# A change to a kernel

A Trainium2 kernel in Tile. Each change is traced through the code before it is run; then its result is given, and at the end why.

## The inputs

From the reference program:

~~~python
D_MODEL = 1024
BATCH = 1
SEQ = 512
DEPTH = 1
N_HEADS = 8
HEAD_DIM = 64
V_DIM = 2 * HEAD_DIM
QK_WIDTH = N_HEADS * 2 * HEAD_DIM
ATTN_WIDTH = N_HEADS * V_DIM
LRU_WIDTH = D_MODEL
LRU_BLOCKS = 8
LRU_BLOCK = LRU_WIDTH // LRU_BLOCKS
CONV_WIDTH = 4
LRU_C = 8.0
D_FF = 4 * D_MODEL
N_BUCKETS = 32
MAX_DISTANCE = 128
Q_BLOCK = 128
EPS = 1e-6
IN_WIDTH = 3 * QK_WIDTH // 2 * 0 + QK_WIDTH + QK_WIDTH + ATTN_WIDTH + 2 * LRU_WIDTH + 2 * D_MODEL
N_NSA_HEADS = 8
N_NSA_KV = 2
NSA_GROUP = N_NSA_HEADS // N_NSA_KV
N_FOX_HEADS = 8
D_NSA = N_NSA_HEADS * HEAD_DIM
D_FOX = N_FOX_HEADS * HEAD_DIM
D_MIX = D_NSA + D_FOX
D_KV = N_NSA_KV * HEAD_DIM
D_PROJ = D_NSA + 6 * D_KV + 3 * N_NSA_HEADS + 3 * D_FOX + N_FOX_HEADS
CMP_BLOCK = 32
CMP_STRIDE = 16
CMP_HIDDEN = 128
SEL_BLOCK = 64
SEL_TOPK = 16
WINDOW = 512
N_EXPERTS = 32
TOP_K = 4
D_FF_2 = D_MODEL
SWIGLU_LIMIT = 7.0
SWIGLU_ALPHA = 1.702
PLE_DIM = 256
NEG = -1e30
FORCED_SCORE = 1e9
_drawn_inputs = setup_inputs
def setup_inputs(seed=0):
    out = dict(first_inputs(seed))
    for name, value in second_inputs(seed + 1).items():
        if name != "x":
            out[name + "_2"] = value
    return out
def setup_inputs(seed=0):
    import zlib
    import numpy as np
    out = dict(_drawn_inputs(seed))
    spreads = {}
    factors = {'lambda_q1': 130.727,
     'b_rg_a': 8.0,
     'b_rg_x': 8.0,
     'ln1_2': 2.77,
     'pe_cmp_k_2': 5.148,
     'gn_nsa_2': 12.923,
     'gn_fox_2': 12.805,
     'b_router_2': 14.208,
     'b_up_2': 37.777,
     'b_down_2': 116.098,
     'ln_ple_2': 200.0,
     'ln_f_2': 22.443,
     'pe_cmp_v_2': 4.031,
     'ln2_2': 4.626}
    for name, (base, spread) in spreads.items():
        noise = np.random.default_rng([zlib.crc32(name.encode()), seed]).standard_normal(out[name].shape)
        drawn = base * np.exp(spread * noise) if base else spread * noise
        out[name] = __import__('jax').numpy.asarray(drawn.astype(out[name].dtype))
    for name, factor in factors.items():
        out[name] = (out[name] * factor).astype(out[name].dtype)
    return out
~~~

## The kernel

This version passes the check below. Parts that the changes do not touch are left out, as marked.

~~~python
import math
from contextlib import ExitStack
from functools import partial
import numpy as np
import concourse.bass as bass
import concourse.tile as tile
from concourse import mybir
from concourse.bass import ds
F32 = mybir.dt.float32
F32R = mybir.dt.float32r
BF = mybir.dt.bfloat16
I32 = mybir.dt.int32
U32 = mybir.dt.uint32
AF = mybir.ActivationFunctionType
OP = mybir.AluOpType
AX = mybir.AxisListType
# ... lines 17 to 21 left out
S, D, TB, KC = 512, 1024, 4, 8
NE, TT = 32, 128
GELU_C = 0.7978845608028654
CST = {"ident": (0, 128), "flip": (128, 128), "before": (256, 128), "ones": (384, 128),
# ... lines 26 to 28 left out
def constants():
    c = np.zeros((128, CSTW), np.float32)
    def put(name, a):
        o, n = CST[name]
        c[:, o:o + n] = np.asarray(a, np.float32).reshape(128, n)
# ... lines 34 to 62 left out
    oh = np.zeros((33, 640), np.float32)
# ... lines 64 to 69 left out
def chunks(w, cols=256):
    k, n = w.shape
    return np.ascontiguousarray(w.reshape(k // 128, 128, n // cols, cols).transpose(2, 1, 0, 3))
def lay_out(inp):
# ... lines 74 to 92 left out
    o["w_down"] = np.concatenate([chunks(a["w_down"][0][q * 1024:(q + 1) * 1024]) for q in range(4)])
    o["relb"] = np.concatenate([a["rel_bias"], np.ones((1, 8), np.float32)])
# ... lines 95 to 99 left out
    cols = [r(kc, 128), r(vc, 128), r(ks, 128), r(kw, 128)] + qn
    for j in range(4):
        cols += [r(qf + 128 * j, 128), r(kf + 128 * j, 128)]
    cols += [r(vs, 128), r(vw, 128), r(vf, 512)]
    o["w_in2"] = chunks(w2[:, np.concatenate(cols)])
    gf = np.zeros((D, 64), np.float32)
# ... lines 106 to 112 left out
    o["pe_c"] = np.concatenate([pair(a["pe_cmp_k_2"][0]), pair(a["pe_cmp_v_2"][0])], 2)
    o["w_out2"] = chunks(a["w_out_2"][0])
    o["w_r"] = chunks(a["w_router_2"][0], 32)[0]
    o["ln2c"] = rows8(a["ln2_2"][0])
    o["b_r"] = a["b_router_2"]
    o["w_up2"] = np.ascontiguousarray(
# ... lines 119 to 125 stand in the diff
    return {k: np.ascontiguousarray(v) for k, v in o.items()}
class K:
    def __init__(self, ctx, tc, a, out, dbg=None):
        self.ctx, self.tc, self.nc, self.a, self.out, self.dbg = ctx, tc, tc.nc, a, out, dbg
    def tap(self, name, ap):
        if self.dbg and name in self.dbg:
            self.nc.sync.dma_start(self.dbg[name], ap)
    def setup(self):
        tc, nc, ctx = self.tc, self.nc, self.ctx
        self.cp = ctx.enter_context(tc.tile_pool(name="cp", bufs=1))
        self.wp = ctx.enter_context(tc.tile_pool(name="wp", bufs=2))
        self.sm = ctx.enter_context(tc.tile_pool(name="sm", bufs=4))
        self.psum = ctx.enter_context(tc.tile_pool(name="ps", bufs=2, space=PSUM))
        self.dr = ctx.enter_context(tc.tile_pool(name="dr", bufs=1, space=DRAM))
        self.c = {}
        for n in ("ident", "nhalf", "flip", "ones"):
            o, w = CST[n]
            t = self.cp.tile([128, w], F32, name="c_" + n)
            nc.scalar.dma_start(t, self.a["cst"][:, o:o + w])
            self.c[n] = t
        self.ident = self.c["ident"]
        self.bigs = ExitStack()
        self.big = self.bigs.enter_context(tc.tile_pool(name="big", bufs=1, side="right"))
    def const(self, pool, n):
        o, w = CST[n]
        t = pool.tile([128, w], F32, name="c_" + n)
        self.nc.scalar.dma_start(t, self.a["cst"][:, o:o + w])
        return t
    def pm(self, name, *dims):
        t = self.psum.tile([128, 512], F32, name=name)[:, :math.prod(dims)]
        if len(dims) == 1:
            return t
        ax = "abcd"[:len(dims)]
        return t.rearrange(f"p ({' '.join(ax)}) -> p {' '.join(ax)}", **dict(zip(ax, dims)))
    def load_w(self, src, to=None):
        nc = self.nc
        raw = self.wp.tile([128, 8, 256], F32, name="raw")
        nc.sync.dma_start(raw, src)
        wh, wl = to or [self.wp.tile([128, 8, 256], F32R, name=n) for n in ("wh", "wl")]
        nc.scalar.activation(wh, raw, AF.Copy)
        nc.vector.tensor_tensor(wl, raw, wh.bitcast(F32), op=OP.subtract)
        return wh, wl
    def rstd(self, ss, width):
        n = ss.shape[1]
        m = self.sm.tile([128, n], F32, name=f"rm{n}")
        self.nc.vector.tensor_scalar(m, ss, 1.0 / width, EPS, op0=OP.mult, op1=OP.add)
        r = self.sm.tile([128, n], F32, name=f"rs{n}")
        self.nc.gpsimd.tensor_tensor(r, m, self.c["nhalf"][:, :n], op=OP.pow)
        return r
    def split(self, hi, lo, src, scale=None):
        nc = self.nc
        if scale is None:
            nc.scalar.activation(hi, src, AF.Copy)
            nc.vector.tensor_tensor(lo, src, hi.bitcast(F32), op=OP.subtract)
        else:
            nc.scalar.activation(hi, src, AF.Copy, scale=scale)
            nc.vector.scalar_tensor_tensor(lo, src, scale, hi.bitcast(F32), op0=OP.mult, op1=OP.subtract)
    def load_4(self, src, extra):
        e = [self.big.tile([128, 2, 8, 256], F32R, name=n) for n in extra]
        return [self.load_w(src[j], (e[j - 2][:, 0], e[j - 2][:, 1]) if j > 1 else None) for j in range(4)]
    def add_rows(self, ws, tb, act, j):
        p = self.pm("mm" if j % 2 else "lg", 256)
        self.n_mode(ws[j], tb, act, p)
        c = slice(j * 256, j * 256 + 256)
        self.nc.vector.tensor_tensor(self.x[:, tb, c], self.x[:, tb, c], p, op=OP.add)
# ... lines 191 to 194 left out
    def t_mode(self, w, m, act, ps, width=128, half=None):
        wh, wl = w
# ... lines 197 to 201 left out
    def n_mode(self, w, tb, act, ps, kc=KC):
        wh, wl = w
        ah, al = act
        c = slice(tb * 128, tb * 128 + 128)
        self.mm3(ps, [x for k in range(kc) for x in
                      ((ah[:, k, c], wh[:, k]), (ah[:, k, c], wl[:, k]), (al[:, k, c], wh[:, k]))])
    def gain(self, pool, i, bufs=1, queue=None):
# ... lines 209 to 212 left out
    def norm_rows(self, x, g, h, tb, segs=1):
        nc = self.nc
        ss = self.sm.tile([128, segs], F32, name="ss")
        w = D // segs
        for s in range(segs):
            c = slice(s * w, s * w + w)
            nc.scalar.activation(h[:, c], x[:, tb, c], AF.Square, accum_out=ss[:, s:s + 1])
        r = self.rstd(ss, w)
        for s in range(segs):
            c = slice(s * w, s * w + w)
            nc.vector.scalar_tensor_tensor(h[:, c], x[:, tb, c], r[:, s:s + 1], g[:, c], op0=OP.mult, op1=OP.mult)
        return r
# ... lines 225 to 247 left out
    def bt(self, n):
        return self.big.tile([128, KC, S], F32R, name=n)
    def xrows(self):
        return self.big.tile([128, TB, D], F32, name="b0")
    def block1(self):
        tc, nc, a = self.tc, self.nc, self.a
        hT = self.bt("b0"), self.bt("b1")
        self.rows, self.vs = {}, {}
        with tc.tile_pool(name="t0", bufs=1) as t0:
# ... lines 257 to 262 left out
                h = t0.tile([128, D], F32, name="hrow", bufs=2)
# ... lines 264 to 266 left out
        with tc.tile_pool(name="tn", bufs=2) as tn:
            self.tn = tn
            with tc.tile_pool(name="tr", bufs=2) as t1:
# ... lines 270 to 273 left out
            with tc.tile_pool(name="ta", bufs=2) as t1:
                self.attention1(t1, hT)
            with tc.tile_pool(name="tm", bufs=1) as tm:
# ... lines 277 to 283 left out
    def bias_table(self, t0):
# ... lines 285 to 295 left out
        oh = t0.tile([33, 640], F32, name="oh", bufs=1)
# ... lines 297 to 305 left out
        ws = [self.load_w(a["w_in"][j])]
# ... lines 307 to 333 left out
        rows, vs, heads = self.rows, self.vs, {}
# ... lines 335 to 350 left out
            bias = t1.tile([128, S], F32, name="bias")
# ... lines 352 to 354 left out
        late = []
# ... lines 356 to 372 left out
        for _ in fill:
# ... lines 374 to 387 left out
        pr = t0.tile([128, 64], F32, name="lprod", bufs=1)
# ... lines 389 to 397 left out
        q, k, bias = head
# ... lines 399 to 423 left out
        at = t1.tile([128, 4, 128], F32, name="at")
# ... lines 425 to 435 left out
        ss = self.sm.tile([128, TB], F32, name="ss4")
        nc.vector.tensor_reduce(ss, o, axis=AX.X, op=OP.add)
# ... lines 438 to 441 left out
        for tb in range(TB):
            nc.tensor.transpose(pt[:, tb], o[:, tb], self.ident)
        self.split(attn[0][:, h], attn[1][:, h], pt.rearrange("p t q -> p (t q)"), scale=gs[:, 2:3])
    def rnn(self, t1, hT):
        nc, a = self.nc, self.a
        rc = self.cp.tile([128, 8, 8], F32, name="rnn_c")
# ... lines 448 to 461 left out
        for j in range(4):
            wx = self.load_w(a["w_in"][12 + j])
            wg = self.load_w(a["w_in"][16 + j])
            for m in range(2):
# ... lines 466 to 475 left out
                for g in range(2):
                    pg = self.pm("lg", S)
# ... lines 478 to 502 left out
    def merge_part(self, j, hT):
        nc, a = self.nc, self.a
        part = self.part_a, self.part_r = self.row().rearrange("p (m t) -> p m t", m=2), [self.column(j % 2) for _ in range(2)]
# ... lines 506 to 515 left out
    def merge1(self, tm, hT):
# ... lines 517 to 533 left out
        for tb in range(TB):
            nc.scalar.dma_start(self.x[:, tb], a["x"][tb * 128:(tb + 1) * 128, :])
        ws = self.load_4(a["w_out"], ("b4", "b5"))
        self.h2 = self.bt("b2"), self.bt("b3")
        for tb in range(TB):
# ... lines 539 to 544 left out
    def mlp1(self, tm):
        nc, a = self.nc, self.a
        g = self.gain(tm, 2)
        for q in range(4):
            up = (self.bt("b4"), self.bt("b5")) if q % 2 == 0 else [tm.tile([128, KC, S], F32R, name=f"mg{i}") for i in range(2)]
            for c in range(4):
# ... lines 551 to 556 left out
                for m in range(2):
# ... lines 558 to 560 left out
                    nc.scalar.activation(r, ps[m], AF.Relu)
                    nc.vector.tensor_mul(r, r, r)
                    self.split(up[0][:, 2 * c + m], up[1][:, 2 * c + m], r)
            wd = a["w_down"][4 * q:4 * q + 4]
            if q < 3:
                for c in range(4):
                    w = self.load_w(wd[c])
                    for tb in range(TB):
                        p = self.pm("mm", 256)
                        self.n_mode(w, tb, up, p)
                        cc = slice(c * 256, c * 256 + 256)
                        nc.vector.tensor_tensor(self.x[:, tb, cc], self.x[:, tb, cc], p, op=OP.add)
                continue
            ws = self.load_4(wd, ("b4", "b5"))
            self.u = self.bt("b2"), self.bt("b3")
            for tb in range(TB):
                for j in range(4):
                    self.add_rows(ws, tb, up, j)
                h = self.row()
                self.norm_rows(self.x, g, h, tb)
                self.to_t(h, tb, *self.u)
    def block2(self):
        tc, a = self.tc, self.a
        self.acc = self.dr.tile([S + TT, D], F32, name="acc")
        self.xs = self.dr.tile([S + TT, D], F32, name="xs")
        with tc.tile_pool(name="t6", bufs=1) as t6:
            mix = self.attention2(t6, self.u)
        self.rts = ExitStack()
        self.rt = self.rts.enter_context(tc.tile_pool(name="rt", bufs=1))
        with tc.tile_pool(name="t7", bufs=1) as t7:
# ... lines 591 to 600 stand in the diff
        nc, a, tc = self.nc, self.a, self.tc
        self.o = o = self.big.tile([128, TB, D], F32, name="b1")
        qks = self.big.tile([128, 6, S], F32, name="b4")
        qn, ksw = [qks[:, i] for i in range(4)], [qks[:, 4 + i] for i in range(2)]
        vvn = self.big.tile([128, TB * D], F32, name="b5")
        vv = vvn[:, 0:TB * 768].rearrange("p (t c) -> p t c", t=TB)
        neg8 = vvn[:8, TB * 768:]
        f0, _ = CST["neg8"]
        nc.scalar.dma_start(neg8, a["cst"][:8, f0:f0 + 1024])
        dist = self.const(t6, "dist")
        qsc = self.const(t6, "qscale")
        off = [0, 128, 384, 768]
        late, heads = [], {}
        def v_chunk(i):
            w = self.load_w(a["w_in2"][8 + i])
            for t2 in range(2):
                p = self.pm("mm", 2, 256)
                for k in range(2):
                    self.n_mode(w, 2 * t2 + k, u, p[:, k])
                    if k == 0:
                        yield
                nc.scalar.activation(vv[:, 2 * t2:2 * t2 + 2, i * 256:i * 256 + 256], p, AF.Copy)
                yield
        def columns(i, done):
            w = self.load_w(a["w_in2"][i])
            for m in range(2):
                p = self.pm("mm", S)
                for half in range(2):
                    self.t_mode(w, m, u, p, half=half)
                    if half == 0:
                        yield
                done(m, p)
                yield
# ... lines 634 to 662 left out
            h = tx.tile([128, D], F32, name="hrow", bufs=2)
# ... lines 664 to 675 left out
        with tc.tile_pool(name="tf", bufs=1) as tf:
            run(v_chunk(1))
            with tc.tile_pool(name="tg", bufs=1) as tg:
# ... lines 679 to 682 left out
            def dense():
                yield from fox_qk(1)
                with tc.tile_pool(name="tk", bufs=1) as tk:
                    pkv = {}
                    yield from columns(0, pkv.__setitem__)
                    two = [fox_qk(2), self.compress(t6, tk, pkv, heads)]
# ... lines 689 to 713 left out
        with tc.tile_pool(name="tc", bufs=1) as tcp:
            self.compressed(t6, tcp, qn, *heads["c"], gate)
        with tc.tile_pool(name="tx", bufs=1) as tx:
            g = self.gain(tx, 6)
            mix = self.bt("b2"), self.bt("b3")
# ... lines 719 to 736 left out
    def map_block(self, tp, qb, q, k, bias, slope, s, pv, v, done, act=0, bank="lg"):
        nc = self.nc
        n = (qb + 1) * 128
        lg = self.pm(bank, S)
# ... lines 741 to 750 left out
        at = tp.tile([128, 4, 128], F32, name="at", bufs=3)
# ... lines 752 to 760 left out
    def gates(self, t6, tg, u):
# ... lines 762 to 764 left out
        wh = tg.tile([128, KC, 64], F32R, name="gfh")
        wl = tg.tile([128, KC, 64], F32R, name="gfl")
# ... lines 767 to 772 left out
        for tb in range(TB):
# ... lines 774 to 785 left out
        for tb in range(TB):
            nc.tensor.transpose(pc[:8, tb], z[:, tb], self.ident)
        ct = t6.tile([8, S], F32, name="ct")
        nc.vector.tensor_tensor_scan(ct, self.c["ones"][:8, 0:1].to_broadcast([8, S]), pc[:8].rearrange("p t q -> p (t q)"), 0.0, OP.mult, OP.add)
        pq = self.pm("tr", 4, 128)
        for tb in range(TB):
# ... lines 792 to 795 left out
    def compress(self, t6, tk, pkv, heads):
# ... lines 797 to 804 left out
        for i, p in sorted(pkv.items()):
            e = tk.tile([128, 16, 2, 31], F32, name="kve")
            for g in range(2):
                for par in range(2):
                    src = p[g * 64:g * 64 + 64, par:S]
                    src = bass.AP(tensor=src.tensor, offset=src.offset, ap=[list(src.ap[0]), [2, 16], [16, 31]])
                    rows = slice(par * 64, par * 64 + 64)
# ... lines 812 to 828 left out
            po = self.pm("lg", S)
# ... lines 830 to 848 left out
    def compressed(self, t6, tc, qn, kc, vc, gate):
# ... lines 850 to 855 left out
        for t2 in range(2):
# ... lines 857 to 861 left out
            lg = self.pm("lg", 2, 4, 2, 32)
            for u in range(2):
                qb = 2 * t2 + u
                for j in range(4):
                    nc.tensor.matmul(lg[:, u, j], qn[j][:, qb * 128:qb * 128 + 128], kc, start=True, stop=True)
            st = tc.tile([128, 16, 32], F32, name="cst")
            sv = st.rearrange("p (u j g) c -> p u j (g c)", u=2, j=4)
            for j in range(4):
                nc.vector.scalar_tensor_tensor(sv[:, :, j], lg[:, :, j].rearrange("p u g c -> p u (g c)"), 2.0 ** -(j + 1),
                                               cb[:, :, j].rearrange("p u g c -> p u (g c)"), op0=OP.mult, op1=OP.add)
            m = self.sm.tile([128, 16], F32, name="cmax")
            nc.vector.tensor_reduce(m, st, axis=AX.X, op=OP.max)
            nc.vector.tensor_tensor(st, st, m[:, :, None].to_broadcast([128, 16, 32]), op=OP.subtract)
            nc.scalar.activation(st, st, AF.Exp)
            s = self.sm.tile([128, 2, 4, 2], F32, name="csum")
            nc.vector.tensor_reduce(s.rearrange("p u j g -> p (u j g)"), st, axis=AX.X, op=OP.add)
# ... lines 878 to 884 left out
            for u in range(2):
                sv = st.rearrange("p (u j g) c -> p u g j c", u=2, j=4)
                rv = s.rearrange("p u j g -> p u g j")
                nc.vector.tensor_tensor(pn[:, u], sv[:, u], rv[:, u, :, :, None].to_broadcast([128, 2, 4, 32]), op=OP.mult)
            pt = self.pm("tr", 4, 128)
            for u in range(2):
                for g in range(2):
                    nc.tensor.transpose(pt[:, 2 * u + g], pn[:, u, g].rearrange("p j c -> p (j c)"), self.ident)
            at = t6.tile([128, 4, 128], F32, name="at", bufs=3)
            nc.scalar.activation(at, pt, AF.Copy)
            for u in range(2):
                po = self.pm("lg", 512)
                for g in range(2):
                    nc.tensor.matmul(po[:, g * 256:g * 256 + 256], at[:, 2 * u + g], vc[g].rearrange("p r d -> p (r d)"),
# ... lines 899 to 907 stand in the diff
        with self.tc.issue_after(self.written.ins):
            for n in range(2, 4):
                self.fetch(n)
    def fetch(self, n, queue=None):
        if n < NE * 12:
            name, _, i = self.ORDER[n % 12]
            src = self.a[name][n // 12, i]
        elif n < NE * 12 + 5:
            i = n - NE * 12
            src = (self.a["w_pg"][i - 1] if i else self.a["w_ple"]).rearrange("p k f -> p (k f)")
        else:
# ... lines 919 to 926 stand in the diff
        with ExitStack() as es:
            mp = es.enter_context(tc.tile_pool(name="mp", bufs=1))
            m = self.m = {}
            m["mm"] = [self.pm(n, 512) for n in ("mm", "mm", "lg", "lg")]
            m["bb"] = [self.pm("pv", 512) for i in range(2)]
            m["tr"] = [self.pm("tr", 4, 128) for i in range(2)]
# ... lines 933 to 940 stand in the diff
            h = mp.tile([128, 2, KC, 128], F32R, name="h")
            m["h"] = h[:, 0], h[:, 1]
            xb = mp.tile([128, 2, KC, 128], F32R, name="xb")
            m["xb"] = xb[:, 0], xb[:, 1]
            b5 = self.big.tile([128, 4, D], F32, name="b5")
            m["xg"] = [mp.tile([128, D], F32, name="xg"), b5[:, 0]]
            for i, n in enumerate(("y", "act", "actb")):
# ... lines 948 to 975 stand in the diff
                with tc.If((flags[e // 16] >> (e % 16)) & 1) as cmp:
                    self.expert(e, True)
                with cmp.Else():
# ... lines 979 to 984 stand in the diff
                    self.far(er, it)
        self.rts.close()
    def slot_tiles(self, mp, n):
        return {"q": mp.tile([128, 4, 6], F32, name=n + "q"), "f": mp.tile([128, 4], F32, name=n + "f"),
                "idx": mp.tile([128, 4, 1], I32, name=n + "i"), "w": mp.tile([128, 4], F32, name=n + "w")}
    def tr(self):
# ... lines 991 to 997 stand in the diff
    def scatter(self, y, sl, i):
        self.nc.gpsimd.indirect_dma_start(out=self.acc[:],
                                          out_offset=bass.IndirectOffsetOnAxis(ap=sl["idx"][:, i], axis=0), in_=y,
                                          in_offset=None, compute_op=OP.add)
    def flip(self, rows, to, h):
        p = self.tr()
        for k in range(4):
            self.nc.tensor.transpose(p[:, k], rows[:, (4 * h + k) * 128:(4 * h + k + 1) * 128], self.ident)
        self.split(to[0][:, 4 * h:4 * h + 4], to[1][:, 4 * h:4 * h + 4], p)
    def part(self, p, x, i, pair, one):
        nc = self.nc
        name, c, _ = self.ORDER[i]
# ... lines 1010 to 1030 stand in the diff
        if i < 8:
            return mm[(s + i // 2) % 4]
        return mm[(s + i % 2) % 4]
    def finish(self, e):
        nc, m = self.nc, self.m
        sl, i = m["sl"][e // 4 % 2], e % 4
        for c in range(2):
            nc.scalar.activation(m["y"][0][:, 512 * c:512 * c + 512], self.bank(e, 8 + c), AF.Copy, scale=sl["w"][:, i:i + 1])
        self.scatter(m["y"][0], sl, i)
    def expert(self, e, two):
        nc, m = self.nc, self.m
        one = m["one"][e % 2]
        x = m["x"][e % 2]
        sb = m["sl"][2]
        bb = m["bb"]
        if two:
            po = m["pos"]
            nc.vector.tensor_scalar(po, self.posm[:, :, e:e + 1], -128.0, None, op0=OP.add)
# ... lines 1049 to 1055 stand in the diff
            if i == 7:
                for h in range(2):
# ... lines 1058 to 1072 stand in the diff
                self.select(e + 1)
            if i in (3, 7):
                c = i // 4
                self.swiglu(self.bank(e, i - 3), self.bank(e, i - 1), m["act"][0][:, 512 * c:512 * c + 512])
            if i in (5, 9):
# ... lines 1078 to 1088 stand in the diff
            self.scatter(m["actb"][0], sb, 0)
    def far(self, er, it):
        nc, m, a = self.nc, self.m, self.a
        sb, jb, po, rw, one = m["sl"][2], m["jb"], m["pos"], m["rw"], m["one"][0]
# ... lines 1093 to 1099 stand in the diff
            self.flip(m["xg"][0], m["x"][0], h)
        keep = {(NE * 12 + i) % self.RAW for i in range(5)}
        free = [r for i, r in enumerate(self.raws) if i not in keep]
        for i in range(12):
# ... lines 1104 to 1111 stand in the diff
                self.flip(m["act"][0], m["h"], c)
        for c in range(2):
            nc.scalar.activation(m["y"][0][:, 512 * c:512 * c + 512], self.bank(0, 8 + c), AF.Copy, scale=sb["w"][:, 0:1])
        self.scatter(m["y"][0], sb, 0)
    def route_constants(self, t7):
        nc, a, rt = self.nc, self.a, self.rt
        self.iotab = rt.tile([128, 128], BF, name="iotab")
# ... lines 1119 to 1128 stand in the diff
        nc.scalar.dma_start(self.wr, a["w_r"])
        gc = t7.tile([128, KC], F32, name="gcol")
        nc.scalar.dma_start(gc, a["ln2c"])
        nc.vector.tensor_tensor(self.wr, self.wr, gc[:, :, None].to_broadcast([128, KC, NE]), op=OP.mult)
        self.br = t7.tile([128, NE], F32, name="br")
        s = a["b_r"]
        nc.scalar.dma_start(self.br, bass.AP(tensor=s.tensor, offset=s.offset, ap=[[0, 128], [1, NE]]))
        self.rc = {n: self.const(t7, n) for n in ("iota", "col", "before")}
        nc.vector.tensor_copy(self.iotab, self.rc["iota"])
        z = t7.tile([128, KC, 128], F32, name="xrT", bufs=2).rearrange("p k f -> p (k f)")
        nc.vector.memset(z, 0.0)
        nc.gpsimd.dma_start(self.xs[S:], z)
        nc.gpsimd.dma_start(self.acc[S:], z)
        nc.vector.tensor_copy(self.rw[:, :, :, 0], self.rc["col"][:, 0:1, None].to_broadcast([128, TB, NE]))
        for tb in range(TB):
# ... lines 1144 to 1158 stand in the diff
        xT = t7.tile([128, KC, 128], F32, name="xrT", bufs=2)
        def turn(q):
            p = self.pm("tr", 4, 128)
# ... lines 1162 to 1183 stand in the diff
        nc.vector.max_index(i8, v8, lg)
        nc.vector.tensor_copy(idf, i8)
        a4, a4w, wd, w4, sw = sm("a4", [4, NE]), sm("a4w", [4, NE]), sm("wd", [NE]), sm("w4", [4]), sm("sw", [1])
        msk, sofar = sm("msk", [NE]), self.sofar
        nc.vector.tensor_tensor(a4, self.rc["iota"][:, None, 0:NE].to_broadcast([128, 4, NE]),
                                idf[:, 0:4, None].to_broadcast([128, 4, NE]), op=OP.is_equal)
        nc.vector.tensor_reduce(msk, a4.rearrange("p j e -> p e j"), axis=AX.X, op=OP.add)
        p = self.pm("mm", NE)
# ... lines 1192 to 1237 stand in the diff
        for i in range(n):
            self.noh += 1
            oh = m["oh"][self.noh % 2]
# ... lines 1241 to 1255 stand in the diff
            tp = es.enter_context(tc.tile_pool(name="tp", bufs=1))
            pt = tp.tile([128, 2, S], F32, name="pt")
            nc.scalar.dma_start(pt, a["p_t"])
            g = self.gain(tp, 4, 2)
            g2 = self.gain(tp, 5, 2)
            ph = tp.tile([128, 2, S], F32R, name="pth")
# ... lines 1262 to 1280 stand in the diff
            self.tap("h5", x)
            row = lambda: tp.tile([128, D], F32, name="hrow", bufs=4)
            h = [row() for tb in range(TB)]
            for tb in range(TB):
                self.norm_rows(x, g, h[tb], tb)
            self.to_t(h[0], 0, *hT)
            for tb in range(TB):
                for j in range(4):
                    c = slice(256 * j, 256 * j + 256)
                    p = self.pm("mm" if j % 2 else "lg", 256)
                    self.n_mode(ws[j], tb, hT, p)
                    sg = tp.tile([128, 256], F32, name="psg", bufs=3)
                    nc.scalar.activation(sg, p, AF.Sigmoid)
                    nc.vector.tensor_mul(sg, sg, ple[:, tb, c])
                    nc.vector.tensor_tensor(x[:, tb, c], x[:, tb, c], sg, op=OP.add)
# ... lines 1296 to 1298 left out
                self.norm_rows(x, g2, y, tb)
# ... lines 1300 to 1324 left out
~~~

## The check

Each version is built for the chip and then run in the instruction-level simulator with its race detector on. The run must end, and the outputs must be finite and agree with the reference within bounds. A version can fail by a data race, a semaphore race, a deadlock, NaN or inf, wrong values, a read of memory that it has not written, or a refusal by the build. The simulator fills memory that was never written with NaN and refuses most reads of bytes that still belong to an earlier tile. Tile gives a tile its slot at its first write; tiles of one tag take their slots in the order in which the code first writes them, while other ready work may be reordered; a deadlock over slots is found when the kernel is built. The race detector takes semaphore waits and drains, with what follows from them, as order. Queue order serves between TensorE's matmuls and transposes, except in the row-tile case below; on another engine it does not order a compute instruction's write after an earlier compute instruction's read, whatever the distance. It also counts as data races, when nothing orders them, two engines on one PSUM bank and 32-partition quadrant, reads included; two matmuls from different row tiles of one tiling mode into one bank and quadrant; and two Pool instructions in which different Q7 cores both read or both write the same 16 partitions, the cores being counted from each operand's start partition. A wait on an engine's compute instruction covers its earlier compute instructions. Most reads of SBUF or PSUM bytes last written under another tensor's name are refused, padding included.

## Change 1, to the kernel above

~~~diff
--- before.py
+++ after.py
@@ -119,7 +119,8 @@
         a["w_up_2"][0].reshape(NE, 2, 4, 128, 2, 2, 512).transpose(0, 5, 4, 1, 3, 2, 6)).reshape(NE, 8, 128, 2048)
     o["w_dn2"] = np.ascontiguousarray(
         a["w_down_2"][0].reshape(NE, 2, 4, 128, 2, 512).transpose(0, 4, 1, 3, 2, 5)).reshape(NE, 4, 128, 2048)
-    o["b_ud"] = np.concatenate([a["b_up_2"][0], a["b_down_2"][0]], 1)
+    o["b_up"] = a["b_up_2"][0]
+    o["b_dn"] = a["b_down_2"][0]
     o["p_t"] = np.ascontiguousarray(a["p_2"][0, 0].T.reshape(2, 128, 512).transpose(1, 0, 2))
     o["w_ple"] = chunks(a["w_ple_2"][0], 1024)[0]
     o["w_pg"] = chunks(a["w_ple_gate_2"][0])
@@ -591,10 +592,14 @@
             g2 = self.gain(t7, 3)
             ws = self.load_4(a["w_out2"], ("b4", "b5"))
             self.route_constants(t7)
+            for tb in range(2):
+                for j in range(2):
+                    self.add_rows(ws, tb, mix, j)
             blocks = [self.route(t7, tb, g2, ws, mix) for tb in range(TB)]
             for i in range(TB + 2):
-                for b in blocks[max(i - 2, 0):i + 1][::-1]:
+                for b in blocks[max(i - 4, 0):i + 1][::-1]:
                     next(b, None)
+            self.late = blocks
             self.moe_weights()
         self.tap("x4", self.x)
     def attention2(self, t6, u):
@@ -899,9 +904,9 @@
                                      start=True, stop=True)
                 nc.scalar.activation(self.o[:, 2 * t2 + u, 0:512], po, AF.Copy)
     ORDER = [("w_up2", c, i) for c in range(8) for i in (c,)] + [("w_dn2", 0, 0), ("w_dn2", 1, 2), ("w_dn2", 0, 1), ("w_dn2", 1, 3)]
-    RAW = 7
+    RAW, PAIRS = 9, 3
     def moe_weights(self):
-        b = [self.big.tile([128, 2, 2048], F32, name=n) for n in ("b1", "b2", "b3")]
+        b = [self.big.tile([128, 2, 2048], F32, name=n) for n in ("b1", "b2", "b3", "b0")]
         self.raws = [t[:, i] for t in b for i in range(2)]
         for n in range(2):
             self.fetch(n)
@@ -919,8 +924,8 @@
             return
         (queue or self.nc.sync).dma_start(self.raws[n % self.RAW], src)
     def unfold(self, n):
-        if n < NE * 12:
-            wh, wl = self.pairs[n % 4]
+        if n < NE * 12 + 3:
+            wh, wl = self.pairs[n % self.PAIRS]
             self.split(wh, wl, self.raws[n % self.RAW])
     def moe(self):
         tc, nc, a = self.tc, self.nc, self.a
@@ -933,8 +938,7 @@
             self.ntr = 0
             self.raws.append(mp.tile([128, 2048], F32, name="raw"))
             w = lambda n: self.wp.tile([128, 2048], F32R, name=n)
-            b0 = self.big.tile([128, 2, 2048], F32R, name="b0")
-            self.pairs = [(w("wh"), w("wl")), (w("wh"), w("wl")), (w("raw"), w("raw")), (b0[:, 0], b0[:, 1])]
+            self.pairs = [(w("wh"), w("wl")), (w("wh"), w("wl")), (w("raw"), w("raw"))]
             b4 = self.big.tile([128, 4, KC, 128], F32R, name="b4")
             m["x"] = [(b4[:, 0], b4[:, 1]), (b4[:, 2], b4[:, 3])]
             self.b4 = b4
@@ -948,28 +952,33 @@
                 m[n] = [b5[:, 1 + i]]
             for n in ("g", "sg", "lin"):
                 m[n] = mp.tile([128, 512], F32, name=n)
-            m["one"] = [mp.tile([64, 128], F32R, name=f"one{i}") for i in range(2)]
+            m["one"] = [mp.tile([128, 128], F32R, name=f"one{i}") for i in range(2)]
             m["oh"] = [mp.tile([128, TB, 128], BF, name=f"oh{i}") for i in range(2)]
+            m["seven"] = mp.tile([128, 2], F32, name="seven")
+            for i, v in enumerate((7.0, float(np.float32(1.702) * np.float32(7.0)))):
+                nc.vector.memset(m["seven"][:, i:i + 1], v)
             self.noh = 0
             m["sl"] = [self.slot_tiles(mp, f"s{i}") for i in range(3)]
             m["jb"] = mp.tile([128, 1], F32, name="jb")
             m["pos"] = mp.tile([128, TB, 1], F32, name="farpos")
             m["rw"] = mp.tile([128, TB, 1, 6], BF, name="farrw")
-            put = lambda i, n: self.slots(m["sl"][0], self.posm[:, :, i:i + n], self.rw[:, :, i:i + n], i)
-            put(0, 1)
+            m["rc"] = {n: self.const(mp, n) for n in ("iota8", "ecode", "jcode")}
+            m["rk"] = mp.tile([128, 64], F32, name="rk")
+            self.slots(m["sl"][0], self.posm[:, :, 0:1], self.rw[:, :, 0:1], only=3)
             first = self.gather(m["xg"][0], m["sl"][0], 0)
-            for n in range(2):
-                self.unfold(n)
             with tc.issue_after(first.ins):
                 for n in range(4, self.RAW + 2):
+                    if n >= self.RAW:
+                        self.unfold(n - self.RAW)
                     self.fetch(n, nc.gpsimd)
-            self.select(0)
-            put(1, 3)
-            self.overflow(mp, m["g"], m["lin"])
+            self.overflow(mp)
+            while self.late:
+                self.late = [b for b in self.late if next(b, 0) != 0]
             flags = [nc.values_load(self.ovi[0:1, 17 + i:18 + i], min_val=0, max_val=65535,
                                     skip_runtime_bounds_check_because="sixteen bits") for i in range(2)]
             nfar = nc.values_load(self.ovi[0:1, 16:17], min_val=0, max_val=8,
                                   skip_runtime_bounds_check_because="at most 8 tiles of 128 beyond 256 rows of an expert")
+            self.select(0)
             for h in range(2):
                 self.flip(m["xg"][0], m["x"][0], h)
             for e in range(NE):
@@ -979,6 +988,7 @@
                     self.expert(e, False)
             self.finish(NE - 1)
             with tc.If(nfar > 0):
+                self.beyond()
                 with tc.For_i(0, nfar, 1) as it:
                     er = nc.values_load(self.ovi[0:1, ds(it, 1)], engines=(mybir.EngineType.SP, mybir.EngineType.DVE),
                                         min_val=0, max_val=NE - 1, skip_runtime_bounds_check_because="an expert's number")
@@ -991,7 +1001,7 @@
         self.ntr += 1
         return self.m["tr"][self.ntr % 2]
     def select(self, e):
-        self.nc.vector.tensor_copy(self.m["one"][e % 2], self.eye2[:, e:e + 1].to_broadcast([64, 128]))
+        self.nc.vector.tensor_copy(self.m["one"][e % 2], self.eye2[:, e:e + 1].to_broadcast([128, 128]))
     def gather(self, to, sl, i):
         return self.nc.gpsimd.indirect_dma_start(out=to, out_offset=None, in_=self.xs[:],
                                                  in_offset=bass.IndirectOffsetOnAxis(ap=sl["idx"][:, i], axis=0))
@@ -1010,21 +1020,23 @@
         if name == "w_up2":
             kh, col = c % 2, D * (c // 2 % 2) + 512 * (c // 4)
         else:
-            kh, col = (i - 8) // 2, 2 * D + 512 * c
-        if kh == 0:
-            nc.tensor.matmul(p, one, self.bud[:, col:col + 512], start=True, stop=False)
+            kh = (i - 8) // 2
+        up = name == "w_up2"
+        if up and kh == 0:
+            r = slice(64 * (col // D), 64 * (col // D) + 64)
+            nc.tensor.matmul(p, one[r], self.bup[r, col % D:col % D + 512], start=True, stop=False)
         wh, wl = [t.rearrange("p (k f) -> p k f", k=4) for t in pair]
         for k in range(4):
             kk = 4 * kh + k
-            nc.tensor.matmul(p, x[0][:, kk], wh[:, k], start=False, stop=False)
+            nc.tensor.matmul(p, x[0][:, kk], wh[:, k], start=not up and kk == 0, stop=False)
             nc.tensor.matmul(p, x[0][:, kk], wl[:, k], start=False, stop=False)
             nc.tensor.matmul(p, x[1][:, kk], wh[:, k], start=False, stop=(kk == KC - 1))
     def swiglu(self, pg, pl, act):
         nc, m = self.nc, self.m
-        nc.vector.tensor_scalar(m["g"], pg, 7.0, None, op0=OP.min)
-        nc.scalar.activation(m["sg"], m["g"], AF.Sigmoid, scale=1.702)
+        nc.scalar.activation(m["sg"], pg, AF.Relu, scale=-1.0, bias=m["seven"][:, 0:1])
+        nc.scalar.activation(m["sg"], m["sg"], AF.Sigmoid, scale=-1.702, bias=m["seven"][:, 1:2])
+        nc.vector.scalar_tensor_tensor(m["g"], pg, 7.0, m["sg"], op0=OP.min, op1=OP.mult)
         nc.vector.tensor_scalar(m["lin"], pl, -7.0, 7.0, op0=OP.max, op1=OP.min)
-        nc.vector.tensor_tensor(m["g"], m["g"], m["sg"], op=OP.mult)
         nc.vector.scalar_tensor_tensor(act, m["lin"], 1.0, m["g"], op0=OP.add, op1=OP.mult)
     def bank(self, e, i):
         mm, s = self.m["mm"], 2 * (e % 2)
@@ -1049,7 +1061,7 @@
             self.slots(sb, po, self.rw[:, :, e:e + 1])
             self.gather(m["actb"][0], sb, 0)
         def second(i):
-            self.part(bb[i // 2 % 2] if i < 8 else bb[i % 2], m["xb"], i, self.pairs[(e * 12 + i) % 4], one)
+            self.part(bb[i // 2 % 2] if i < 8 else bb[i % 2], m["xb"], i, self.pairs[(e * 12 + i) % self.PAIRS], one)
             if i in (3, 7):
                 c = i // 4
                 self.swiglu(bb[0], bb[1], m["actb"][0][:, 512 * c:512 * c + 512])
@@ -1058,15 +1070,15 @@
                     self.flip(m["actb"][0], m["xb"], h)
         for i in range(12):
             n = e * 12 + i
-            if two and i > 1:
-                second(i - 2)
+            if two and i > 0:
+                second(i - 1)
             self.unfold(n + 2)
             self.fetch(n + 2 + self.RAW)
-            self.part(self.bank(e, i), x if i < 8 else m["h"], i, self.pairs[n % 4], one)
+            self.part(self.bank(e, i), x if i < 8 else m["h"], i, self.pairs[n % self.PAIRS], one)
             if i == 0 and e:
                 self.finish(e - 1)
-            if i == 1 and e % 4 == 3 and e + 1 < NE:
-                g = slice(e + 1, e + 5)
+            if i == 1 and (e == 0 or e % 4 == 3 and e + 1 < NE):
+                g = slice(e + 1, e + 5) if e else slice(0, 4)
                 self.slots(m["sl"][(e + 1) // 4 % 2], self.posm[:, :, g], self.rw[:, :, g])
             if i == 2 and e + 1 < NE:
                 self.gather(m["xg"][(e + 1) % 2], m["sl"][(e + 1) // 4 % 2], (e + 1) % 4)
@@ -1078,11 +1090,10 @@
                 self.flip(m["act"][0], m["h"], i // 8)
             if i in (6, 8) and e + 1 < NE:
                 self.flip(m["xg"][(e + 1) % 2], m["x"][(e + 1) % 2], (i - 6) // 2)
-            if two and i == 1:
+            if two and i == 0:
                 for h in range(2):
                     self.flip(m["actb"][0], m["xb"], h)
         if two:
-            second(10)
             second(11)
             for c in range(2):
                 nc.scalar.activation(m["actb"][0][:, 512 * c:512 * c + 512], bb[c], AF.Copy, scale=sb["w"][:, 0:1])
@@ -1093,7 +1104,7 @@
         nc.vector.tensor_copy(jb, self.ovf[:, ds(it + 8, 1)])
         nc.vector.tensor_scalar(po, self.posm[:, :, ds(er, 1)], jb, None, op0=OP.subtract)
         nc.vector.tensor_copy(rw, self.rw[:, :, ds(er, 1), :])
-        nc.vector.tensor_copy(one, self.eye2[:, ds(er, 1)].to_broadcast([64, 128]))
+        nc.vector.tensor_copy(one, self.eye2[:, ds(er, 1)].to_broadcast([128, 128]))
         self.slots(sb, po, rw)
         self.gather(m["xg"][0], sb, 0)
         for h in range(2):
@@ -1104,8 +1115,8 @@
             name, _, k = self.ORDER[i]
             raw = free[i % len(free)]
             nc.sync.dma_start(raw, a[name][ds(er, 1), k].rearrange("a p f -> p (a f)"))
-            self.split(*self.pairs[i % 4], raw)
-            self.part(self.bank(0, i), m["x"][0] if i < 8 else m["h"], i, self.pairs[i % 4], one)
+            self.split(*self.pairs[i % self.PAIRS], raw)
+            self.part(self.bank(0, i), m["x"][0] if i < 8 else m["h"], i, self.pairs[i % self.PAIRS], one)
             if i in (3, 7):
                 c = i // 4
                 self.swiglu(self.bank(0, i - 3), self.bank(0, i - 1), m["act"][0][:, 512 * c:512 * c + 512])
@@ -1119,10 +1130,10 @@
         self.posm = rt.tile([128, TB, NE], F32, name="posm")
         self.rw = rt.tile([128, TB, NE, 6], BF, name="rwt")
         self.slotc = self.const(rt, "slot")
-        self.eye2 = rt.tile([64, 32], F32, name="eye2")
-        o, _ = CST["eye2"]
-        nc.scalar.dma_start(self.eye2, a["cst"][:64, o:o + 32])
-        self.bud = rt.tile([64, 3 * D], F32R, name="bud")
+        self.eye2 = self.const(rt, "eye2")
+        self.bup = rt.tile([128, D], F32R, name="bup")
+        self.bdn = rt.tile([96, D], F32R, name="bdn")
+        self.w3 = rt.tile([128, TB, 3, NE], F32R, name="w3")
         self.ovf = rt.tile([128, 19], F32, name="ovf")
         self.ovi = rt.tile([128, 19], I32, name="ovi")
         self.wr = t7.tile([128, KC, NE], F32, name="wr")
@@ -1144,15 +1155,17 @@
             nc.vector.memset(self.rw[:, tb, :, 1], float(tb * 128))
         nc.vector.memset(self.rw[:, :, :, 2], 1.0)
         self.sofar = rt.tile([128, TB, NE], F32, name="sofar")
-        for i in range(3):
-            b = t7.tile([64, D], F32, name="braw")
-            for h in range(2):
-                nc.scalar.dma_start(b[32 * h:32 * h + 32], a["b_ud"][:, i * D:(i + 1) * D])
-            c = slice(i * D, (i + 1) * D)
-            nc.scalar.activation(self.bud[:, c], b, AF.Copy)
+        for to, name, cols in ((self.bup, "b_up", (0, 0, D, D)), (self.bdn, "b_dn", (0, 0, 0))):
+            n = 32 * len(cols)
+            b = t7.tile([128, D], F32, name="braw")
+            for i, c in enumerate(cols):
+                nc.scalar.dma_start(b[32 * i:32 * i + 32], a[name][:, c:c + D])
+            nc.scalar.activation(to, b[:n], AF.Copy)
             t = t7.tile([128, KC, 128], F32, name="xrT", bufs=2).rearrange("p k f -> p (k f)")
-            nc.vector.tensor_copy(t[32:64], self.bud.bitcast(F32)[32:64, c])
-            nc.vector.tensor_tensor(self.bud[32:64, c], b[32:64], t[32:64], op=OP.subtract)
+            for i in (1, 3) if n == 128 else (2,):
+                r = slice(32 * i, 32 * i + 32)
+                nc.vector.tensor_copy(t[r], to.bitcast(F32)[r])
+                nc.vector.tensor_tensor(to[r], b[r], t[r], op=OP.subtract)
     def route(self, t7, tb, g, ws, mix):
         nc, a, x = self.nc, self.a, self.x
         rows = slice(tb * 128, tb * 128 + 128)
@@ -1162,22 +1175,28 @@
             for k in range(4):
                 nc.tensor.transpose(p[:, k], x[:, tb, (4 * q + k) * 128:(4 * q + k + 1) * 128], self.ident)
             nc.scalar.activation(xT[:, 4 * q:4 * q + 4], p, AF.Copy)
+        h = t7.tile([128, D], F32, name="hrow", bufs=2)
+        ss = self.sm.tile([128, 4], F32, name="ss4")
         for j in range(4):
-            self.add_rows(ws, tb, mix, j)
+            if tb > 1 or j > 1:
+                self.add_rows(ws, tb, mix, j)
+            c = slice(j * 256, j * 256 + 256)
+            nc.scalar.activation(h[:, c], x[:, tb, c], AF.Square, accum_out=ss[:, j:j + 1])
             if j == 2:
                 turn(0)
         turn(1)
-        nc.scalar.dma_start(self.acc[rows, :], x[:, tb])
-        h = t7.tile([128, D], F32, name="hrow", bufs=2)
-        r = self.norm_rows(x, g, h, tb)
-        self.written = nc.sync.dma_start(self.xs[rows, :], h)
+        s1 = self.sm.tile([128, 1], F32, name="ss1")
+        nc.vector.tensor_reduce(s1, ss, axis=AX.X, op=OP.add)
+        r = self.rstd(s1, D)
         yield
         p = self.pm("mm", NE)
         for k in range(KC):
             nc.tensor.matmul(p, xT[:, k], self.wr[:, k], start=(k == 0), stop=(k == KC - 1))
-        sm = lambda n, shape, dt=F32: t7.tile([128, *shape], dt, name=n)
+        sm = lambda n, shape, dt=F32: self.rt.tile([128, *shape], dt, name=n)
         lg = sm("rlg", [NE])
         nc.vector.scalar_tensor_tensor(lg, p, r, self.br, op0=OP.mult, op1=OP.add)
+        nc.vector.scalar_tensor_tensor(h, x[:, tb], r, g, op0=OP.mult, op1=OP.mult)
+        self.written = nc.sync.dma_start(self.xs[rows, :], h)
         yield
         v8, i8, idf = sm("v8", [8]), sm("i8", [8], U32), sm("idf", [8])
         nc.vector.max(v8, lg)
@@ -1192,46 +1211,68 @@
         if tb:
             nc.tensor.matmul(p, self.c["ones"], sofar[:, tb - 1], start=True, stop=False)
         nc.tensor.matmul(p, self.rc["before"], msk, start=(tb == 0), stop=True)
+        nc.vector.scalar_tensor_tensor(self.posm[:, tb], p, 1.0, msk, op0=OP.add, op1=OP.mult)
+        nc.vector.tensor_scalar(self.posm[:, tb], self.posm[:, tb], -1.0, None, op0=OP.add)
+        if tb:
+            nc.vector.tensor_tensor(sofar[:, tb], sofar[:, tb - 1], msk, op=OP.add)
+        else:
+            nc.vector.tensor_copy(sofar[:, 0], msk)
+        yield
         nc.vector.tensor_scalar(w4, v8[:, 0:4], v8[:, 0:1], None, op0=OP.subtract)
         nc.scalar.activation(w4, w4, AF.Exp, accum_out=sw)
         nc.vector.reciprocal(sw, sw)
         nc.vector.tensor_scalar(w4, w4, sw, None, op0=OP.mult)
         nc.vector.tensor_tensor(a4w, a4, w4[:, :, None].to_broadcast([128, 4, NE]), op=OP.mult)
         nc.vector.tensor_reduce(wd, a4w.rearrange("p j e -> p e j"), axis=AX.X, op=OP.add)
+        w3 = self.w3[:, tb]
+        for i in (0, 2):
+            nc.scalar.activation(w3[:, i], wd, AF.Copy)
+        nc.vector.tensor_tensor(w3[:, 1], wd, w3[:, 0].bitcast(F32), op=OP.subtract)
         for i in range(3):
             nc.vector.tensor_copy(self.rw[:, tb, :, 3 + i], wd)
             if i < 2:
                 nc.vector.tensor_tensor(wd, wd, self.rw[:, tb, :, 3 + i], op=OP.subtract)
-        nc.vector.scalar_tensor_tensor(self.posm[:, tb], p, 1.0, msk, op0=OP.add, op1=OP.mult)
-        nc.vector.tensor_scalar(self.posm[:, tb], self.posm[:, tb], -1.0, None, op0=OP.add)
-        if tb:
-            nc.vector.tensor_tensor(sofar[:, tb], sofar[:, tb - 1], msk, op=OP.add)
-        else:
-            nc.vector.tensor_copy(sofar[:, 0], msk)
-    def overflow(self, mp, eq, t):
+        yield
+        p = self.pm("tr", 4, 128)
+        nc.tensor.transpose(p[:96, 0], w3.bitcast(F32).rearrange("p a e -> p (a e)"), self.ident)
+        wT = self.rt.tile([96, 128], F32R, name="wT", bufs=2)
+        nc.scalar.activation(wT, p[:96, 0], AF.Copy)
+        for c in range(2):
+            cc = slice(512 * c, 512 * c + 512)
+            p = self.pm("lg", 512)
+            nc.tensor.matmul(p, wT, self.bdn[:, cc], start=True, stop=True)
+            nc.vector.tensor_tensor(x[:, tb, cc], x[:, tb, cc], p, op=OP.add)
+        nc.scalar.dma_start(self.acc[rows, :], x[:, tb])
+    def overflow(self, mp):
         nc, ones = self.nc, self.c["ones"]
-        rc = {n: self.const(mp, n) for n in ("iota8", "ecode", "jcode", "pow")}
+        o, _ = CST["pow"]
+        po = mp.tile([128, 32], F32, name="c_pow")
+        nc.scalar.dma_start(po, self.a["cst"][:, o:o + 32])
         p = self.tr().rearrange("p a b -> p (a b)")
         nc.tensor.matmul(p[:, :NE], ones, self.sofar[:, TB - 1], start=True, stop=True)
-        ov = mp.tile([128, 3, NE], F32, name="ov")
+        ov = self.m["ov"] = mp.tile([128, 3, NE], F32, name="ov")
         for j in range(3):
             nc.vector.tensor_scalar(ov[:, j], p[:, :NE], 128.0 * (j + 1), None, op0=OP.is_gt)
-        nc.vector.tensor_mul(ov[:, 0], ov[:, 0], rc["pow"])
+        nc.vector.tensor_mul(ov[:, 0], ov[:, 0], po)
         nc.vector.tensor_reduce(self.ovf[:, 17:19], ov[:, 0].rearrange("p (a e) -> p a e", a=2), axis=AX.X, op=OP.add)
-        ovv = ov[:, 1:3].rearrange("p j e -> p (j e)")
-        rk = mp.tile([128, 64], F32, name="rk")
+        nc.vector.tensor_reduce(self.ovf[:, 16:17], ov[:, 1:3].rearrange("p j e -> p (j e)"), axis=AX.X, op=OP.add)
+        nc.vector.tensor_copy(self.ovi[:, 16:19], self.ovf[:, 16:19])
+    def beyond(self):
+        nc, m, ones = self.nc, self.m, self.c["ones"]
+        rc = m["rc"]
+        ovv = m["ov"][:, 1:3].rearrange("p j e -> p (j e)")
+        rk = m["rk"]
         nc.vector.tensor_tensor_scan(rk, ones[:, 0:64], ovv, 0.0, OP.mult, OP.add)
-        nc.vector.tensor_copy(self.ovf[:, 16:17], rk[:, 63:64])
         nc.vector.tensor_tensor(rk, rk, ovv, op=OP.mult)
         nc.vector.tensor_scalar(rk, rk, -1.0, None, op0=OP.add)
-        eq, t = [v.rearrange("p (a b) -> p a b", a=8) for v in (eq, t)]
+        eq, t = [m[n].rearrange("p (a b) -> p a b", a=8) for n in ("g", "lin")]
         nc.vector.tensor_tensor(eq, rc["iota8"][:, :, None].to_broadcast([128, 8, 64]),
                                 rk[:, None, :].to_broadcast([128, 8, 64]), op=OP.is_equal)
         for i, n in enumerate(("ecode", "jcode")):
             nc.vector.tensor_tensor(t, eq, rc[n][:, None, :].to_broadcast([128, 8, 64]), op=OP.mult)
             nc.vector.tensor_reduce(self.ovf[:, 8 * i:8 * i + 8], t, axis=AX.X, op=OP.add)
-        nc.vector.tensor_copy(self.ovi, self.ovf)
-    def slots(self, to, pos, rw, at=0):
+        nc.vector.tensor_copy(self.ovi[:, 0:16], self.ovf[:, 0:16])
+    def slots(self, to, pos, rw, at=0, only=6):
         nc, m = self.nc, self.m
         n = pos.shape[2]
         p = self.tr().rearrange("p a b -> p (a b)")
@@ -1241,15 +1282,16 @@
             for tb in range(TB):
                 nc.vector.tensor_scalar(oh[:, tb], self.iotab, pos[:, tb, i:i + 1], None, op0=OP.is_equal)
             for tb in range(TB):
-                nc.tensor.matmul(p[:, 6 * i:6 * i + 6], oh[:, tb], rw[:, tb, i], start=(tb == 0), stop=(tb == TB - 1))
+                nc.tensor.matmul(p[:, 6 * i:6 * i + only], oh[:, tb], rw[:, tb, i, 0:only], start=(tb == 0), stop=(tb == TB - 1))
         c = slice(at, at + n)
         q = to["q"][:, c]
-        nc.vector.tensor_copy(q.rearrange("p a b -> p (a b)"), p[:, :6 * n])
+        nc.vector.tensor_copy(q[:, :, 0:only], p[:, :6 * n].rearrange("p (a b) -> p a b", b=6)[:, :, 0:only])
         nc.vector.tensor_scalar(q[:, :, 2], q[:, :, 2], -1.0, 1.0, op0=OP.mult, op1=OP.add)
         nc.vector.tensor_tensor(q[:, :, 2], q[:, :, 2], self.slotc[:, :n], op=OP.mult)
         nc.vector.tensor_reduce(to["f"][:, c], q[:, :, 0:3], axis=AX.X, op=OP.add)
         nc.vector.tensor_copy(to["idx"][:, c, 0], to["f"][:, c])
-        nc.vector.tensor_reduce(to["w"][:, c], q[:, :, 3:6], axis=AX.X, op=OP.add)
+        if only == 6:
+            nc.vector.tensor_reduce(to["w"][:, c], q[:, :, 3:6], axis=AX.X, op=OP.add)
     def tail(self):
         tc, nc, a = self.tc, self.nc, self.a
         with ExitStack() as es:
@@ -1262,19 +1304,20 @@
             pl = tp.tile([128, 2, S], F32R, name="ptl")
             self.split(ph, pl, pt)
             n = NE * 12
-            pairs = [tuple(self.b4[:, 2 * i:2 * i + 2].rearrange("p a k f -> p (a k f)") for i in range(2))] + self.pairs
-            for i in range(5):
-                self.split(*pairs[i], self.raws[(n + i) % self.RAW])
+            more = [tp.tile([128, 2048], F32R, name=f"wg{i}") for i in range(2)]
+            pairs = self.pairs + [more, self.pairs[0]]
+            self.split(*more, self.raws[(n + 3) % self.RAW])
+            ple = self.big.tile([128, TB, D], F32, name="b0")
             wh, wl = [t.rearrange("p (k f) -> p k f", k=2) for t in pairs[0]]
-            ws = [[t.rearrange("p (k f) -> p k f", k=8) for t in pr] for pr in pairs[1:]]
-            ple = self.big.tile([128, TB, D], F32, name="b5")
             for tb in range(TB):
                 for c in range(2):
-                    p = self.pm("mm", 512)
+                    p = self.pm("mm" if c else "lg", 512)
                     cc = slice(512 * c, 512 * c + 512)
                     self.n_mode((wh[:, :, cc], wl[:, :, cc]), tb, (ph, pl), p, kc=2)
                     nc.scalar.activation(ple[:, tb, cc], p, AF.Copy)
-            x = self.big.tile([128, TB, D], F32, name="b1")
+            self.split(*pairs[0], self.raws[(n + 4) % self.RAW])
+            ws = [[t.rearrange("p (k f) -> p k f", k=8) for t in pr] for pr in pairs[1:]]
+            x = self.big.tile([128, TB, D], F32, name="b4")
             hT = self.bt("b2"), self.bt("b3")
             for tb in range(TB):
                 nc.sync.dma_start(x[:, tb], self.acc[tb * 128:(tb + 1) * 128, :])
~~~

### Trace

1. The diff in order.
- `lay_out`: `b_ud` becomes `b_up` (32 rows, 2D columns) and `b_dn` (32 rows, D columns).
- `block2`: four `add_rows` calls are hoisted, the route window grows from 3 to 5 blocks, and `self.late = blocks` is set.
- `RAW` goes 7 to 9 and `PAIRS` is 3. `moe_weights` also claims big tag `b0`.
- `unfold`: limit NE*12+3, pairs modulo 3.
- `moe`: `one` is [128,128]; `seven`, `rc` and `rk` are new; the first `slots` uses `only=3`; the late generators are drained after `overflow`; `select(0)` moves.
- `select`: 128 partitions. `part`: bias for up only, on 64-row slices. `swiglu`: Relu reads PSUM, and Relu and Sigmoid take bias pointers.
- `expert`: `second` lags by one, and slots 0..3 are refilled at e=0.
- `route_constants`: `eye2`, `bup`, `bdn`, `w3`. `route`: five segments, tiles in `rt`, and a last segment using PSUM `tr` and `lg`.
- `overflow` is split into `overflow` and `beyond`. `slots` gains `only`. `tail` gets new pairs and big tags `b0` and `b4`.

2. Bias layout. For `bup`, cols (0,0,D,D) fill partitions 0-31 and 32-63 with the gate half, 64-95 and 96-127 with the linear half. The activation rounds all of them, then blocks 1 and 3 become `b[r] - t[r]`. Both inputs of that subtract start in one quadrant.
For `bdn`, block 2 becomes the low part, so the blocks are hi, hi, lo. `w3` holds hi, lo, hi. The 96-row product is hi·hi + lo·hi + hi·lo, which is correct. Adding sum(w·b_down) to each row of `acc` replaces the bias that used to be scaled in each expert.

3. `part`, for i=0,2,4,6: col is 0, D, 512, D+512, so r is 0:64, 64:128, 0:64, 64:128. Could two row tiles of the 64-row mode meet in one bank? `bank` gives mm[s], mm[s+1], mm[s+2], mm[s+3] with s 0 or 2, so the even entries see only rows 0-63 and the odd ones only rows 64-127. The second tile's `bb[0]` and `bb[1]` split the same way. Closed.
Down pieces: i=8,9 have kh=0, where `start=not up and kk == 0` holds on the first matmul only; i=10,11 have kh=1 and continue. Closed.
`eye2` must repeat the identity in rows 64-127. The lines that fill it are left out, so this stays undecided.

4. `swiglu`: Relu(7-g) = 7-min(g,7). Sigmoid(-1.702·(7-min) + 1.702·7) = sigmoid(1.702·min(g,7)). The `scalar_tensor_tensor` then yields min(g,7)·sg. The vector read of `pg` has one PSUM input. `seven` is written by memset under its own name beforehand. Closed.

5. Raw ring. `moe_weights` makes four big tiles of two slots, and `mp` adds one, so there are 9. Fetches 0..8 fill all slots. Fetches 9 and 10 follow `unfold(0)` and `unfold(1)`. At expert n=0: `unfold(2)`, then `fetch(11)` into slot 2. At a middle n=100: unfold 102, fetch 111, both slot 3. At n=383: `unfold(385)` is under 387. The tail splits n+3 and n+4 itself. Closed.
Pairs: unfold(n+2) overwrites the pair of n-1, and `second(i - 1)` is issued just before it. For i=11, `second(11)` reads pair 383%3 = 2 (e=31), while the last unfold, n=385, wrote pair 1. Closed.

6. Route schedule. The yields follow r, the `xs` write, `sofar`, and the `rw` copies: four yields, segments s0..s4. The loop runs i=0..5.
- i=0: b0 s0. i=1: b1 s0, b0 s1. i=2: b2 s0, b1 s1, b0 s2.
- i=3: b3 s0, b2 s1, b1 s2, b0 s3.
- i=4: b3 s1, b2 s2, b1 s3, b0 s4.
- i=5: `blocks[1:6]` reversed: b3 s2, b2 s3, b1 s4.
Left over: b2 s4, b3 s3 and b3 s4.

7. One-slot tags in `rt`. `v8` and `a4` of b1 are written in s2, emitted before b0 s3 reads b0's. Is that a cycle? b0 s3 needs only b0's own tiles and no PSUM, so it is ready work and may run first. `rlg` of b2 waits for b1's `max_index`, which waits for b0 s3; b2's `mm` tile takes one bank and b1's the other. No edge returns. Closed.

8. Big tag `b0`. Fetches 6 and 7 are the first writes of the new `b0` tile, and they need `self.x` released. b2 s4 and b3 s4 still access `x` and are emitted later. Those segments use TensorE, ScalarE, VectorE and a scalar-queue DMA, and nothing from these fetches. By slot dependencies alone the fetches can wait for them, provided s4 itself can run. That condition leads to the next step.

9. PSUM in the drained segments. `pm` takes a tile of the named tag from a pool with `bufs=2`. Tags `mm`, `lg`, `pv` and `tr`, at two banks of 2 KiB each, fill all eight banks. In `moe`:
`m["tr"] = [self.pm("tr", 4, 128) for i in range(2)]`.
`self.slots(m["sl"][0], ..., only=3)` calls `self.tr()` with `ntr` going to 1, so its matmuls are the first write of `m["tr"][1]`. `self.overflow(mp)` calls it again, so `m["tr"][0]` is first written by the `ones` matmul. Both `tr` slots now belong to the long-lived tiles.
Then `while self.late:` calls next: b0 and b1 are exhausted and return 0. b2 enters s4 and runs `p = self.pm("tr", 4, 128)` followed by `nc.tensor.transpose(p[:96, 0], ...)`. This is a third tile on a two-slot tag.

10. Can that tile get a slot? A slot is free only when every accessor of its holder is done. Both holders are used afterwards: `for h in range(2): self.flip(m["xg"][0], m["x"][0], h)` uses each once, and every expert uses them in `flip` and `slots`, inside the `tc.If` / `Else` bodies too. So b2's transpose must come after the expert loop's last use.
Could the scheduler simply put s4 after that? s4 ends in `nc.scalar.dma_start(self.acc[rows, :], x[:, tb])`. `finish` and `scatter` accumulate into `self.acc[:]` with `compute_op=OP.add`, traced later, so they depend on those row writes. `self.finish(e - 1)` stands inside expert e's If body from e=1 on, and the same bodies hold the flips through `m["tr"]`. An If body is scheduled as a unit.
The cycle: b2's `tr` tile waits for release of `m["tr"]`; the release waits for the expert bodies; those wait for the `acc` write of b2; that write waits for the bias add, hence `wT`, hence b2's `tr` tile.

11. A second, independent edge closes the same loop. Raw slots 6 and 7 wait for `self.x` (step 8), which waits for s4. Expert 0's `unfold(6)` reads raw slot 6, and its body also uses `m["tr"]`. So even expert 0 cannot complete.
Tag `lg` does not have this trouble: `m["mm"][2:4]` are first written at expert 0, after s4's `pm("lg", 512)` in code order. Only `tr` is held early.

12. Remaining places, briefly. `slots(only=3)` writes columns 0:3 of q and reads only those; its weights are written at e=0, i=1, before `finish(0)`. `beyond` writes `ovi[:, 0:16]` before the far loop reads it. In `tail`, `pairs[0]` is split again after its `ple` matmuls. No earlier fault appears there.

13. Weighing. The `eye2` rows are undecided and could only matter at run time. The slot cycle over `tr` holds on every schedule and is met while the kernel is built. The forecast is a deadlock over PSUM slots, found by the build.

Verdict before the run: it deadlocks (chance of passing: 5 in 100).

### Result

The version deadlocked.

~~~text
DeadlockException: Deadlock detected!
Tile tr_12072 (needed by I-12073, InstMatmult from kernel.py::1237) is waiting for a slot of tag 'tr' (without tag= or offset=, a tile's tag is its name) of pool 'ps' (bufs=2); all of that tag's slots are held by tr_11988, tr_11989.
Tile b0_11973 (needed by I-12052, InstDMACopy from kernel.py::925) is waiting for a slot of tag 'b0' (without tag= or offset=, a tile's tag is its name) of pool 'big' (bufs=1); all of that tag's slots are held by b0_4479.
If the tiles on a line above must be live at the same time, raise bufs= for their tag or give some of them another tag.
  line 1364, in kernel: with tile.TileContext(nc) as tc, ExitStack() as ctx:
~~~

## Trying a fix

Steps 9 and 10 found it: tr_12072 is block 2's transpose; tr_11988 and tr_11989 are `m["tr"]`. b0_11973 waits as in step 8. The transpose needs another tag. Separately, step 5 missed that, as the last expert stops at `unfold(385)`, piece 386 is never split for the tail.

~~~diff
--- before.py
+++ after.py
@@ -994,4 +994,6 @@
                                         min_val=0, max_val=NE - 1, skip_runtime_bounds_check_because="an expert's number")
                     self.far(er, it)
+            for n in range(NE * 12, NE * 12 + 3):
+                self.unfold(n)
         self.rts.close()
     def slot_tiles(self, mp, n):
@@ -1234,5 +1236,5 @@
                 nc.vector.tensor_tensor(wd, wd, self.rw[:, tb, :, 3 + i], op=OP.subtract)
         yield
-        p = self.pm("tr", 4, 128)
+        p = self.pm("pv", 4, 128)
         nc.tensor.transpose(p[:96, 0], w3.bitcast(F32).rearrange("p a e -> p (a e)"), self.ident)
         wT = self.rt.tile([96, 128], F32R, name="wT", bufs=2)
~~~

The two `pv` slots belong to `m["bb"]`, first written in expert bodies, after the last segments; so the transposes get slots, and `x` then frees b0. Splitting 384 to 386 after `far` fills pair 2 and restores pairs that `far` overwrites; `keep` preserves their raw slots. No PSUM bank is added. Remaining risks are the undecided `eye2` rows, the SBUF total, and races that the deadlock hid. Chance of passing: 70 in 100.

The patched version passed the check.

The run confirms the check's pass, not each hunk alone, nor behaviour on a chip. The patch cures the slot wait: the `pv` tiles are free then. The added loop cures the missing 386. It splits 384 and 385 a second time, so the early splits of these two in the last expert no longer serve the tail. Its placement also guards them against `far`, which rewrites the pairs when `nfar > 0`; whether this run entered that body is not shown.

## Why change 1 failed

A tile takes its slot at its first write, as the check's text states, and frees it only after its last use; a third tile must wait for a holder. Before the change, every block finished before `moe` began. The second rule: a piece that the tail reads from a pair of `self.pairs` must be the last one split into that pair before the read. The removed loop split all five in the tail, after `far`.

On a chip. The build stops while the instructions are being ordered, so no program exists and nothing reaches a chip.

The trace in hindsight. Steps 9 and 10 decided it, with step 8 giving the `b0` half; the message confirms both waits.

Step 5 is right that the tail splits n+3 and n+4 itself, and it names the last unfold, n=385, but its "Closed" after the raw ring is false. The tail also reads pieces 384, 385 and 386 from `self.pairs`, and pair 386%3 = 2 still held an expert's weights (piece 383's, where `far` does not run). Step 12's "No earlier fault appears there" left this too, a wrong-values fault hidden behind the deadlock and not run by itself. Neither step asked whether `far` rewrites those pairs after the last expert has split 384 and 385.

The `eye2` doubt in step 3 rested on left-out lines; the patched version leaves them unchanged and passes. Step 11's view that `lg` is free agrees with the run, since the late segments still take `lg` there.

To carry over. When generator work is deferred past long-lived tiles that fill a tag, check each tile it still requests against the holders' later uses. When a ring's depth changes, or the calls that fill it move, list every piece the tail reads, find the call that unfolds it, and check that nothing rewrites its pair in between.
